# A change to a kernel

A Trainium2 kernel in Tile. Each change is traced through the code before it is run; then its result is given, and at the end why.

## The inputs

From the reference program:

~~~python
D_MODEL = 1024
BATCH = 1
SEQ = 4096
DEPTH = 1
CHUNK = 64
N_MIXERS = 2
N_POOL_LAYERS = (DEPTH + N_MIXERS - 1) // N_MIXERS
N_GLA_LAYERS = DEPTH // N_MIXERS
POOL_WIDTH = D_MODEL
POOL_WINDOWS = (2, 4, 8, 16)
POOL_GROUPS = len(POOL_WINDOWS)
POOL_GROUP_DIM = POOL_WIDTH // POOL_GROUPS
GLA_HEADS = 4
GLA_KEY_WIDTH = D_MODEL // 2
GLA_VALUE_WIDTH = D_MODEL
GLA_HEAD_K = GLA_KEY_WIDTH // GLA_HEADS
GLA_HEAD_V = GLA_VALUE_WIDTH // GLA_HEADS
GLA_GATE_RANK = 16
GLA_GATE_NORMALIZER = 16.0
GLA_IN_WIDTH = 2 * GLA_KEY_WIDTH + 2 * GLA_VALUE_WIDTH + GLA_GATE_RANK
RMS_EPS = 1e-6
kernel_name = "hybrid_pool_gla_streaming_trunk"
_drawn_inputs = setup_inputs
def setup_inputs(seed: int = 0) -> dict:
    key = jax.random.key(seed)
    ks = jax.random.split(key, 16)
    nrm = jax.random.normal
    f32 = jnp.float32
    NP, NG = N_POOL_LAYERS, N_GLA_LAYERS
    return {
        "x": nrm(ks[0], (BATCH, SEQ, D_MODEL), f32),
        "norm_w": 1.0 + 0.02 * nrm(ks[1], (DEPTH, D_MODEL), f32),
        "pool_in_w": nrm(ks[2], (NP, D_MODEL, 2 * POOL_WIDTH), f32) * D_MODEL ** -0.5,
        "pool_group_w": nrm(ks[3], (NP, POOL_GROUPS, POOL_GROUP_DIM, POOL_GROUP_DIM), f32) * POOL_GROUP_DIM ** -0.5,
        "pool_group_b": 0.02 * nrm(ks[4], (NP, POOL_GROUPS, POOL_GROUP_DIM), f32),
        "pool_scale": 1.0 + 0.1 * nrm(ks[5], (NP, POOL_WIDTH), f32),
        "pool_out_w": nrm(ks[6], (NP, POOL_WIDTH, D_MODEL), f32) * POOL_WIDTH ** -0.5,
        "gla_in_w": nrm(ks[7], (NG, D_MODEL, GLA_IN_WIDTH), f32) * D_MODEL ** -0.5,
        "gla_gk_w": nrm(ks[8], (NG, GLA_GATE_RANK, GLA_KEY_WIDTH), f32) * GLA_GATE_RANK ** -0.5,
        "gla_gk_b": 0.02 * nrm(ks[9], (NG, GLA_KEY_WIDTH), f32),
        "gla_head_norm_w": 1.0 + 0.02 * nrm(ks[10], (NG, GLA_HEAD_V), f32),
        "gla_out_w": nrm(ks[11], (NG, GLA_VALUE_WIDTH, D_MODEL), f32) * GLA_VALUE_WIDTH ** -0.5,
        "final_norm_w": 1.0 + 0.02 * nrm(ks[12], (D_MODEL,), f32),
    }
def setup_inputs(seed=0):
    import zlib
    import numpy as np
    out = dict(_drawn_inputs(seed))
    spreads = {}
    factors = {'norm_w': 3.958, 'pool_group_b': 5.392, 'final_norm_w': 2.888}
    for name, (base, spread) in spreads.items():
        noise = np.random.default_rng([zlib.crc32(name.encode()), seed]).standard_normal(out[name].shape)
        drawn = base * np.exp(spread * noise) if base else spread * noise
        out[name] = __import__('jax').numpy.asarray(drawn.astype(out[name].dtype))
    for name, factor in factors.items():
        out[name] = (out[name] * factor).astype(out[name].dtype)
    return out
~~~

## The kernel

This version passes the check below.

~~~python
from collections import deque
from contextlib import ExitStack
import numpy as np
import concourse.bass as bass
import concourse.tile as tile
from concourse import mybir
from concourse._compat import with_exitstack
F32 = mybir.dt.float32
F32R = mybir.dt.float32r
AF = mybir.ActivationFunctionType
ALU = mybir.AluOpType
P = 128
D = 1024
S = 4096
H = 512
TB = 1024
NB = S // TB
NK = D // P
TO = 512
NBO = S // TO
TH = TO // 2
HIST = 16
NS = 11
NV = 8
EPS = 1e-6
P1, P2, P3, P4, P5, P6, P7 = range(1, 8)
ORDER_IN = (P1, P2, P6, P7, P5, P4, P3)
ORDER_OUT = (P1, P7, P6, P2, P5, P4, P3)
class Slots:
    clock = 0
    def __init__(self, tiles):
        self.free = deque((0, t) for t in tiles)
        self.used = {}
    def age(self):
        return self.free[0][0] if self.free else float("inf")
    def take(self, view):
        _, t = self.free.popleft()
        ap = view(t)
        self.used[id(ap)] = (ap, t)
        return ap
    def give(self, ap):
        _, t = self.used.pop(id(ap))
        Slots.clock += 1
        self.free.append((Slots.clock, t))
@with_exitstack
def kernel_body(
    ctx: ExitStack,
    tc: tile.TileContext,
    x: bass.AP,
    xt: bass.AP,
    in_w: bass.AP,
    wut: bass.AP,
    group_w: bass.AP,
    cols: bass.AP,
    inv_count: bass.AP,
    eye: bass.AP,
    out_w: bass.AP,
    final_w: bass.AP,
    out: bass.AP,
):
    nc = tc.nc
    const = ctx.enter_context(tc.tile_pool(name="const", bufs=1))
    mem = ctx.enter_context(tc.tile_pool(name="mem", bufs=1))
    small = ctx.enter_context(tc.tile_pool(name="small", bufs=2))
    psum = ctx.enter_context(tc.tile_pool(name="psum", bufs=1, space=bass.MemoryType.PSUM))
    dram = ctx.enter_context(tc.tile_pool(name="dram", bufs=1, space=bass.MemoryType.DRAM))
    banks = [psum.tile([P, H], F32, tag=f"bank{i}", name=f"bank{i}") for i in range(8)]
    def new_w(i):
        return [
            mem.tile([P, 2, 2, H], F32R, tag=f"w{i}_{h}", name=f"w{i}_{h}") for h in range(2)
        ]
    w = {i: new_w(i) for i in (P1, P2, P6, P7)}
    ops = [mem.tile([P, 4 * H], F32R, tag=f"op{i}", name=f"op{i}") for i in range(4)]
    st = Slots([mem.tile([P, D], F32, tag=f"st{i}", name=f"st{i}") for i in range(NS)])
    vt = Slots(
        [mem.tile([P, 2 * (HIST + H)], F32, tag=f"vt{i}", name=f"vt{i}") for i in range(NV)]
    )
    def unused_w(*products):
        tiles = [
            mem.tile([P, 4 * H], F32, tag=f"w{i}_{h}", name=f"early{i}_{h}")
            for i in products for h in range(2)
        ]
        return Slots([t[:, j * D : (j + 1) * D] for t in tiles for j in range(2)])
    early, early5 = unused_w(P4, P3), unused_w(P5)
    keep = [3]
    def take(pattern="p (a b) -> p a b", pool=None, **sizes):
        sizes = sizes or {"a": 2}
        if pool is None:
            spare = len(vt.free) > keep[0] or not st.free
            pool = vt if spare and vt.age() < st.age() else st
        return pool.take(lambda t: t[:, 0:D].rearrange(pattern, **sizes))
    def take_v():
        return vt.take(lambda t: t.rearrange("p (a b) -> p a b", a=2))
    def give(ap):
        next(p for p in (st, vt, early, early5) if id(ap) in p.used).give(ap)
    def add(dst, a, b):
        nc.vector.tensor_tensor(out=dst, in0=a, in1=b, op=ALU.add)
    def sub(dst, a, b):
        nc.vector.tensor_tensor(out=dst, in0=a, in1=b, op=ALU.subtract)
    def mul(dst, a, b):
        nc.vector.tensor_tensor(out=dst, in0=a, in1=b, op=ALU.mult)
    def copy(dst, src, func=AF.Copy):
        nc.scalar.activation(dst, src, func)
    def split(dst, src):
        copy(dst[:, 0], src)
        sub(dst[:, 1], src, dst[:, 0].bitcast(F32))
    colt = const.tile([P, 24], F32, name="colt")
    norm_c = [colt[:, k : k + 1] for k in range(NK)]
    bias_c = [colt[:, 8 + k : 9 + k] for k in range(NK)]
    scale_c = [colt[:, 16 + k : 17 + k] for k in range(NK)]
    invt = const.tile([P, 4, HIST], F32, name="invt")
    tails = const.tile([P, 2, 2, HIST], F32, name="tails")
    wvd = [dram.tile([P, 2, H], F32, name=f"wvd{k}") for k in range(4)]
    wbd = {
        i: [dram.tile([P, 2, H], F32, name=f"wbd{i}_{h}") for h in range(2)]
        for i in range(P1, P7 + 1)
    }
    wod = {
        i: [dram.tile([P, 2, H], F32, name=f"wod{i}_{h}") for h in range(2)]
        for i in range(P1, P7 + 1)
    }
    sd = [
        {
            i: [dram.tile([P, 2, H], F32, name=f"sd{b}_{i}_{h}") for h in range(2)]
            for i in (P1, P2, P7, P4)
        }
        for b in range(NB)
    ]
    yd = [dram.tile([P, NK, TO], F32, name=f"yd{b}") for b in range(NBO)]
    rd = [[dram.tile([1, H], F32, name=f"rd{b}_{t}") for t in range(2)] for b in range(NB)]
    def rsqrt(dst, tmp, ms):
        nc.scalar.activation(tmp, ms, AF.Sqrt)
        nc.vector.reciprocal(out=dst, in_=tmp)
        mul(tmp, dst, ms)
        mul(tmp, tmp, dst)
        nc.vector.tensor_scalar(
            out=tmp, in0=tmp, scalar1=-0.5, scalar2=1.5, op0=ALU.mult, op1=ALU.add
        )
        mul(dst, dst, tmp)
    def load_rows(mat, k, c):
        u = take()
        nc.sync.dma_start(
            out=u, in_=mat[k * P : (k + 2) * P, c : c + H].rearrange("(t p) c -> p t c", p=P)
        )
        return u
    def copy_scaled(dst, u, c):
        nc.scalar.activation(dst[:, 0], u, AF.Copy, scale=c)
        nc.vector.scalar_tensor_tensor(
            out=dst[:, 1], in0=u, scalar=c, in1=dst[:, 0].bitcast(F32),
            op0=ALU.mult, op1=ALU.subtract,
        )
    def scale_rows(u, cs):
        for j in range(2):
            nc.scalar.activation(u[:, j], u[:, j], AF.Copy, scale=cs[j])
    def split_scaled(dst, u, cs):
        for j in range(2):
            copy_scaled(dst[:, :, j], u[:, j], cs[j])
    def combine(b11, b21, b12, b22):
        sub(b12, b22, b12)
        add(b11, b12, b11)
        sub(b21, b21, b11)
        t1 = take()
        sub(t1, b22, b11)
        return {P6: b11, P7: b12, P5: t1, P4: b21, P3: b22}
    def pair(cs, h, kh):
        k = 4 * kh + 2 * h
        return cs[k : k + 2]
    def store_weights(dst, h, b11, b21, b12, b22):
        nc.sync.dma_start(out=dst[P1][h], in_=b11)
        nc.sync.dma_start(out=dst[P2][h], in_=b21)
        for i, u in combine(b11, b21, b12, b22).items():
            nc.sync.dma_start(out=dst[i][h], in_=u)
            give(u)
    def make_wb(h):
        g0 = load_rows(in_w, 2 * h, D + H)
        g1 = load_rows(in_w, 4 + 2 * h, D + H)
        v0, v1 = take(), take()
        nc.sync.dma_start(out=v0, in_=wvd[h])
        nc.sync.dma_start(out=v1, in_=wvd[2 + h])
        scale_rows(g0, pair(norm_c, h, 0))
        scale_rows(g1, pair(norm_c, h, 1))
        store_weights(wbd, h, g0, g1, v0, v1)
    def make_wo(h):
        us = {}
        for n in range(2):
            for kh in range(2):
                us[kh, n] = load_rows(out_w, 4 * kh + 2 * h, n * H)
                scale_rows(us[kh, n], pair(scale_c, h, kh))
        store_weights(wod, h, us[0, 0], us[1, 0], us[0, 1], us[1, 1])
    def load_w(src, i):
        for h in range(2):
            u = take()
            nc.sync.dma_start(out=u, in_=src[i][h])
            split(w[i][h], u)
            give(u)
    def load_group_w(q):
        g = take("p (t c) -> p t c", early, t=4)
        for j in range(2):
            c = slice(2 * j, 2 * j + 2)
            nc.sync.dma_start(
                out=g[:, c, :], in_=group_w[2 * q + j].rearrange("(t p) c -> p t c", p=P)
            )
        return g
    def load_wut(q, k, pool):
        r = take("p (k t c) -> p k t c", pool, k=2, t=4)
        nc.sync.dma_start(out=r, in_=wut[q, k : k + 2].rearrange("k p t c -> p k t c"))
        return r
    def fold(q, k, g, r, ps2, o):
        for kk in range(2):
            for j in range(2):
                for t in range(2):
                    mm = nc.tensor.matmul(
                        ps2[kk][:, j * 256 : (j + 1) * 256],
                        r[:, kk, 2 * j + t, :],
                        g[:, 2 * j + t, :],
                        start=(t == 0),
                        stop=(t == 1),
                    )
            with tc.high_priority():
                nc.scalar.activation(o[:, kk], ps2[kk], AF.Copy, scale=norm_c[k + kk])
        give(r)
        return mm
    sums, held = {}, {}
    def load_row(b, half, j, pool=None):
        row = b * TB + (1 - half) * H
        rows = x[row : row + H, :].rearrange("(p j) d -> p j d", j=4)
        u = take("p (a b) -> p a b", pool, a=1)
        nc.sync.dma_start(out=u[:, 0], in_=rows[:, j, :])
        held[b, half, j] = u
    def square_row(b, half, j):
        if j == 0:
            sums[b, half] = small.tile([P, 4], F32, tag="ss", name=f"ss{b}_{half}")
        u = held.pop((b, half, j))
        nc.scalar.activation(
            u[:, 0], u[:, 0], AF.Square, accum_out=sums[b, half][:, j : j + 1]
        )
        give(u)
    def stats(b, half):
        ms = small.tile([P, 4], F32, tag="ms", name=f"ms{b}_{half}")
        nc.vector.tensor_scalar(
            out=ms, in0=sums[b, half], scalar1=1.0 / D, scalar2=EPS, op0=ALU.mult, op1=ALU.add
        )
        tmp = small.tile([P, 4], F32, tag="tmp", name=f"tmp{b}_{half}")
        rs = small.tile([P, 4], F32, tag="rs", name=f"rs{b}_{half}")
        rsqrt(rs, tmp, ms)
        return rs
    def store_rs(b, half, rs):
        nc.sync.dma_start(out=rd[b][half][0].rearrange("(p j) -> p j", j=4), in_=rs)
    def spread_rs(half, rs, after):
        hl = small.tile([P, 2, 4], F32R, tag="hl", name=f"hl{half}")
        split(hl, rs)
        r = w[P7][0]
        for s in range(2):
            nc.vector.tensor_tensor(
                out=r[:, s, 0].rearrange("p (a j) -> p a j", j=4),
                in0=ident.rearrange("p a b -> p (a b)")[:, 0:P].unsqueeze(2).to_broadcast([P, P, 4]),
                in1=hl[:, s].bitcast(F32).unsqueeze(1).to_broadcast([P, P, 4]),
                op=ALU.mult,
            )
        with tc.issue_after(after):
            for s in range(2):
                nc.tensor.matmul(
                    banks[7], ones, r[:, s, 0], start=s == 0, stop=s == 1, skip_group_check=True
                )
        if half == 0:
            rstd[0] = take()
        copy(rstd[0][:, half], banks[7])
    rstd = {}
    def load_rstd(b, half):
        if half == 0:
            rstd[b] = take()
        nc.sync.dma_start(out=rstd[b][:, half], in_=rd[b][half][0].partition_broadcast(P))
    def normalize(b, half, u):
        mul(u, u, rstd[b][:, half].unsqueeze(1).to_broadcast([P, 2, H]))
    xs = [{} for _ in range(NB)]
    turn = [0]
    def next_op(pattern, **sizes):
        t = ops[turn[0] % 4]
        turn[0] += 1
        return t.rearrange(pattern, **sizes)
    def split_halves(us, saved=None):
        ts = []
        for h, u in enumerate(us):
            t = next_op("p (s a b) -> p s a b", s=2, a=2)
            split(t, u)
            if saved is not None:
                nc.scalar.dma_start(out=saved[h], in_=u)
            ts.append(t)
        return ts
    def load_x(b, half, kh):
        us = []
        for h in range(2):
            u = take()
            k = 4 * kh + 2 * h
            nc.sync.dma_start(out=u, in_=xt[2 * b + 1 - half, :, k : k + 2, :])
            us.append(u)
        return us
    def load_saved(b, i):
        us = []
        for h in range(2):
            u = take()
            nc.sync.dma_start(out=u, in_=sd[b][i][h])
            us.append(u)
        return us
    def load_in(q, b, i):
        s = xs[b]
        if i == P1:
            s["11"] = load_saved(b, P1) if q else load_x(b, 0, 0)
        elif i == P2:
            s["12"] = load_saved(b, P2) if q else load_x(b, 0, 1)
        elif i == P6:
            s["21"] = load_saved(b, P7) if q else load_x(b, 1, 0)
            s["22"] = load_saved(b, P4) if q else load_x(b, 1, 1)
    def form_in(q, b, i):
        s = xs[b]
        if i in (P1, P2):
            if q == 0 and b > 0:
                for u in s["11" if i == P1 else "12"]:
                    normalize(b, 0, u)
        elif i == P6:
            s["2"] = [take(pool=early if q == 0 and b == 0 else None) for _ in range(2)]
            for h in range(2):
                if q == 0:
                    sub(s["21"][h], s["11"][h], s["21"][h])
                sub(s["2"][h], s["22"][h], s["21"][h])
        elif i == P5:
            for h in range(2):
                add(s["11"][h], s["2"][h], s["11"][h])
            for u in s.pop("2"):
                give(u)
    def normalize_a2(b):
        for h in range(2):
            normalize(b, 1, xs[b]["21"][h])
            normalize(b, 1, xs[b]["22"][h])
        if b > 0:
            give(rstd.pop(b))
    def split_in(q, b, i):
        s = xs[b]
        key = {P1: "11", P2: "12", P6: "2", P7: "21", P5: "11", P4: "22", P3: "12"}[i]
        raw = q == 0 and b == 0
        unsaved = q == 1 or raw and i in (P1, P2)
        t = split_halves(s[key], None if unsaved else sd[b].get(i))
        if i == P6 and not raw:
            form_s4(b)
        if i not in (P1, P2, P6):
            for u in s.pop(key):
                give(u)
        return t
    def form_s4(b):
        for u, s2 in zip(xs[b]["12"], xs[b]["2"]):
            sub(u, u, s2)
    last_mm = [None]
    def mm3(ps, lt, r, start, stop):
        for n, (a, b) in enumerate(((lt[0], r[0]), (lt[0], r[1]), (lt[1], r[0]))):
            last_mm[0] = nc.tensor.matmul(
                ps, a, b, start=start and n == 0, stop=stop and n == 2, skip_group_check=True
            )
    bank_of = {P1: "x", P2: "x", P6: "y", P5: "y", P3: "y", P7: "v", P4: "v"}
    def product_in(i, t, sets, by_bank):
        ps = sets[bank_of[i]]
        halves = [(h, ct) for h in range(2) for ct in range(4)]
        if by_bank:
            halves = [(h, ct) for ct in range(4) for h in range(2)]
        for h, ct in halves:
            c = slice(ct * P, (ct + 1) * P)
            for kk in range(2):
                mm3(
                    ps[ct],
                    (w[i][h][:, 0, kk, c], w[i][h][:, 1, kk, c]),
                    (t[h][:, 0, kk], t[h][:, 1, kk]),
                    i in (P1, P7) and h == 0 and kk == 0,
                    h == 1 and kk == 1,
                )
    def product_out(i, t, sets):
        ps = sets[bank_of[i]]
        for j in range(2):
            c = slice(j * P, (j + 1) * P)
            for k in range(4):
                wk = w[i][k // 2]
                mm3(
                    ps[j],
                    (t[:, 0, k, c], t[:, 1, k, c]),
                    (wk[:, 0, k % 2], wk[:, 1, k % 2]),
                    i in (P1, P7) and k == 0,
                    k == 3,
                )
    def pool(b, q, half, vs, sgs):
        first = b == 0 and half == 1
        last = b == NB - 1 and half == 0
        end = HIST + H
        for g in range(2):
            grp = 2 * q + g
            win = 2 << grp
            v, sg = vs[g], sgs[g]
            if first:
                nc.vector.memset(v[:, :, 0:HIST], 0.0)
                if win == 2:
                    copy(v[:, :, HIST - 1 : HIST], v[:, :, HIST : HIST + 1])
            else:
                copy(v[:, :, 0:HIST], tails[:, g])
            if not last:
                copy(tails[:, g], v[:, :, H:])
            s = take_v()
            at = HIST
            if win == 2:
                sub(s[:, :, at:], v[:, :, at - 1 : end - 1], v[:, :, at:])
            else:
                lo = HIST - (win - 2)
                add(s[:, :, lo:], v[:, :, lo:end], v[:, :, lo - 1 : end - 1])
                n = 2
                while n < win:
                    lo = HIST - (win - 2 * n)
                    size = end - lo
                    a = at - HIST + lo
                    add(s[:, :, a - n : a - n + size], s[:, :, a : a + size],
                        s[:, :, a - n : a - n + size])
                    at -= n
                    n *= 2
                if first:
                    mul(
                        s[:, :, at : at + HIST], s[:, :, at : at + HIST],
                        invt[:, grp].unsqueeze(1).to_broadcast([P, 2, HIST]),
                    )
                nc.vector.scalar_tensor_tensor(
                    out=s[:, :, at : at + H], in0=s[:, :, at : at + H], scalar=1.0 / win,
                    in1=v[:, :, HIST:], op0=ALU.mult, op1=ALU.subtract,
                )
            for j in range(2):
                nc.vector.scalar_tensor_tensor(
                    out=sg[:, j], in0=s[:, j, at : at + H], scalar=bias_c[2 * grp + j],
                    in1=sg[:, j], op0=ALU.add, op1=ALU.mult,
                )
            nc.sync.dma_start(
                out=yd[2 * b + 1 - half][:, 2 * grp : 2 * grp + 2, :], in_=sg
            )
            give(v)
            give(s)
            give(sg)
    ev = {}
    def cells(us, lo=0):
        return [us[c // 2][:, c % 2, lo:] for c in range(4)]
    def evict_in(b, q, i, sets):
        ps = sets[bank_of[i]]
        raw = q == 0 and b == 0
        if i == P1:
            if raw:
                ev["21"] = [take() for _ in range(2)]
                for c, u in enumerate(cells(ev["21"])):
                    copy(u, ps[c])
            else:
                for c in range(4):
                    copy(sets["y"][c], ps[c])
        elif i == P2:
            ev["11"] = [take() for _ in range(2)]
            for c, u in enumerate(cells(ev["11"])):
                if raw:
                    mul(u, ps[c], rstd[b][:, 0])
                else:
                    copy(u, ps[c], AF.Silu)
            if raw:
                for u in ev["11"]:
                    copy(u, u, AF.Silu)
        elif i == P6:
            if not raw:
                ev["21"] = [take() for _ in range(2)]
            for c, u in enumerate(cells(ev["21"])):
                copy(u, ps[c])
        elif i == P7:
            ev["22"] = [take_v() for _ in range(2)]
            for c, u in enumerate(cells(ev["22"], HIST)):
                copy(u, ps[c])
        elif i == P5:
            for c, u in enumerate(cells(ev["22"], HIST)):
                add(u, ps[c], u)
        elif i == P4:
            for c, u in enumerate(cells(ev["21"])):
                add(u, ps[c], u)
            for u in ev["21"]:
                copy(u, u, AF.Silu)
        else:
            ev["12"] = [take_v() for _ in range(2)]
            for c, u in enumerate(cells(ev["12"], HIST)):
                copy(u, ps[c])
    oxs = [{} for _ in range(NBO)]
    hs = [{} for _ in range(NBO)]
    def load_y(b, half, kh):
        u = take("p (a b) -> p a b", a=4)
        t = (1 - half) * TH
        nc.sync.dma_start(out=u, in_=yd[b][:, 4 * kh : 4 * kh + 4, t : t + TH])
        return u
    def load_h(b, half):
        for j in range(2):
            u = take("p (a b) -> p a b", a=2)
            r = b * TO + (1 - half) * TH + j * P
            nc.sync.dma_start(out=u.rearrange("p a b -> p (a b)"), in_=x[r : r + P, :])
            hs[b][half, j] = u
    def load_o(b, i):
        s = oxs[b]
        if i == P1:
            s["11"] = load_y(b, 0, 0)
        elif i == P7:
            s["21"] = load_y(b, 1, 0)
        elif i == P6:
            s["22"] = load_y(b, 1, 1)
        elif i == P2:
            s["12"] = load_y(b, 0, 1)
            load_h(b, 1)
        elif i == P5:
            load_h(b, 0)
    def split_o(b, i):
        s = oxs[b]
        t = next_op("p (s a b) -> p s a b", s=2, a=4)
        if i == P7:
            s["3"] = take("p (a b) -> p a b", a=4)
            sub(s["3"], s["11"], s["21"])
        elif i == P6:
            add(s["21"], s["21"], s["22"])
            sub(s["11"], s["21"], s["11"])
        elif i == P3:
            sub(s["12"], s["12"], s["11"])
            give(s.pop("11"))
        key = {P1: "11", P7: "3", P6: "11", P2: "12", P5: "21", P4: "22", P3: "12"}[i]
        split(t, s[key])
        if i not in (P1, P6, P2):
            give(s.pop(key))
        return t
    fw = []
    def mean_square(b, half, ss, tag=""):
        n = ss.shape[1]
        ms = small.tile([P, n], F32, tag="ms", name=f"oms{b}_{half}{tag}")
        nc.vector.tensor_scalar(
            out=ms, in0=ss, scalar1=1.0 / D, scalar2=EPS, op0=ALU.mult, op1=ALU.add
        )
        return ms
    def inverse(b, half, ms, tag=""):
        n = ms.shape[1]
        tmp = small.tile([P, n], F32, tag="tmp", name=f"otmp{b}_{half}{tag}")
        rs = small.tile([P, n], F32, tag="rs", name=f"ors{b}_{half}{tag}")
        rsqrt(rs, tmp, ms)
        return rs
    def row_of(b, half, j):
        r = b * TO + (1 - half) * TH + j * P
        return slice(r, r + P)
    def finish(b, half):
        ss = small.tile([P, 2], F32, tag="ss", name=f"oss{b}_{half}")
        us = [hs[b].pop((half, j)) for j in range(2)]
        for j in range(2):
            junk = take("p (a b) -> p a b", a=2)
            nc.scalar.activation(junk, us[j], AF.Square, accum_out=ss[:, j : j + 1])
            give(junk)
        rs = inverse(b, half, mean_square(b, half, ss))
        for j in range(2):
            nc.vector.scalar_tensor_tensor(
                out=us[j], in0=us[j], scalar=rs[:, j : j + 1], in1=fw[0],
                op0=ALU.mult, op1=ALU.mult,
            )
            nc.sync.dma_start(
                out=out[row_of(b, half, j), :], in_=us[j].rearrange("p a b -> p (a b)")
            )
            give(us[j])
    left = {}
    def start_last(b):
        ss = small.tile([P, 2], F32, tag="ss", name=f"lss{b}")
        junk = take()
        for j in range(2):
            u = hs[b][0, j][:, 0]
            nc.scalar.activation(junk[:, j], u, AF.Square, accum_out=ss[:, j : j + 1])
            mul(u, u, fw[0][:, 0])
        left["ms"] = mean_square(b, 0, ss, "l")
        left["junk"] = junk
    def finish_last(b, j):
        u, ms, junk = hs[b].pop((0, j)), left["ms"], left["junk"]
        ss = small.tile([P, 1], F32, tag="ss", name=f"rss{b}_{j}")
        nc.scalar.activation(junk[:, j], u[:, 1], AF.Square, accum_out=ss)
        nc.vector.tensor_scalar(
            out=ss, in0=ss, scalar1=1.0 / D, scalar2=ms[:, j : j + 1], op0=ALU.mult, op1=ALU.add
        )
        rs = inverse(b, 0, ss, f"r{j}")
        rows = row_of(b, 0, j)
        nc.scalar.activation(u[:, 0], u[:, 0], AF.Copy, scale=rs)
        nc.sync.dma_start(out=out[rows, :H], in_=u[:, 0])
        nc.vector.scalar_tensor_tensor(
            out=u[:, 1], in0=u[:, 1], scalar=rs, in1=fw[0][:, 1], op0=ALU.mult, op1=ALU.mult
        )
        nc.sync.dma_start(out=out[rows, H:], in_=u[:, 1])
    def evict_o(b, i, sets):
        ps = sets[bank_of[i]]
        final = b == NBO - 1
        for j in range(2):
            if i == P1:
                copy(sets["y"][j], ps[j])
                continue
            half, n = {P7: (1, 1), P6: (1, 0), P2: (0, 0), P5: (1, 1), P4: (1, 0), P3: (0, 1)}[i]
            u = hs[b][half, j][:, n]
            add(u, ps[j], u)
            if i == P3 and final:
                finish_last(b, j)
        if i == P2 and final:
            start_last(b)
        if i == P4:
            finish(b, 1)
        elif i == P3 and not final:
            finish(b, 0)
    steps = [("a", b, i) for b in range(NB) for i in ORDER_IN]
    steps += [("b", b, i) for b in range(NB) for i in ORDER_IN]
    steps += [("o", b, i) for b in range(NBO) for i in ORDER_OUT]
    split_up = {}
    def step(n):
        return steps[n] if n < len(steps) else (None, 0, 0)
    def load(n):
        kind, b, i = step(n)
        if kind == "o":
            load_o(b, i)
        elif kind:
            load_in(kind == "b", b, i)
    def form(n):
        kind, b, i = step(n)
        if kind in ("a", "b"):
            form_in(kind == "b", b, i)
    def split_step(n):
        kind, b, i = step(n)
        if kind == "o":
            split_up[n] = split_o(b, i)
        elif kind:
            split_up[n] = split_in(kind == "b", b, i)
    def sets_of(kind, b):
        if kind == "o":
            r = 3 * b
            p = [banks[2 * ((r + j) % 4) : 2 * ((r + j) % 4) + 2] for j in range(3)]
            return {"x": p[0], "v": p[1], "y": p[2]}
        return {"x": banks[0:4], "v": banks[0:4], "y": banks[4:8]}
    def run(n):
        kind, b, i = steps[n]
        sets = sets_of(kind, b)
        if kind == "o":
            product_out(i, split_up.pop(n), sets)
            evict_o(b, i, sets)
        else:
            product_in(i, split_up.pop(n), sets, i == P1)
            if n == 1:
                return
            evict_in(b, 0 if kind == "a" else 1, i, sets)
    pending = []
    def pool_later(n):
        kind, b, i = steps[n]
        if i == P4:
            args = (b, 0 if kind == "a" else 1, 1, ev.pop("22"), ev.pop("21"))
            wait = 0 if kind == "a" else 1 if b < NB - 1 else 2
        elif i == P3:
            args = (b, 0 if kind == "a" else 1, 0, ev.pop("12"), ev.pop("11"))
            wait = 1 if kind == "a" else 2 if b < NB - 1 else 5
        else:
            return
        pending.append((n + wait, args))
    def pool_due(n):
        while pending and pending[0][0] <= n:
            pool(*pending.pop(0)[1])
    warm = ops[3][:, 0:H]
    nc.vector.memset(warm.bitcast(F32), 0.0)
    for c in range(12):
        nc.tensor.matmul(
            banks[4 + c % 4], warm[:, 0:P], warm, start=True, stop=True, skip_group_check=True
        )
    nc.scalar.dma_start(out=colt, in_=cols)
    xs[0]["11"] = [take() for _ in range(2)]
    g0 = [take() for _ in range(2)]
    first = [next_op("p (s a b) -> p s a b", s=2, a=2) for _ in range(2)]
    for k in range(4):
        h, kk = divmod(k, 2)
        with tc.high_priority():
            nc.sync.dma_start(out=xs[0]["11"][h][:, kk], in_=xt[1, :, k, :])
            nc.scalar.dma_start(out=g0[h][:, kk], in_=in_w[k * P : (k + 1) * P, D : D + H])
    for k in range(4):
        h, kk = divmod(k, 2)
        split(first[h][:, :, kk], xs[0]["11"][h][:, kk])
        copy_scaled(w[P1][h][:, :, kk], g0[h][:, kk], norm_c[k])
        for ct in range(4):
            c = slice(ct * P, (ct + 1) * P)
            wk = w[P1][h]
            mm3(
                banks[ct], (wk[:, 0, kk, c], wk[:, 1, kk, c]),
                (first[h][:, 0, kk], first[h][:, 1, kk]), k == 0, k == 3,
            )
    load(1)
    g1 = [load_rows(in_w, 4 + 2 * h, D) for h in range(2)]
    ident = take(pool=early)
    nc.sync.dma_start(out=ident.rearrange("p a b -> p (a b)")[:, 0:P], in_=eye)
    ones = w[P7][1][:, 0, 0, 0:P]
    nc.vector.memset(ones.bitcast(F32), 1.0)
    with tc.high_priority():
        evict_in(0, 0, P1, sets_of("a", 0))
    split_step(1)
    for h in range(2):
        split_scaled(w[P2][h], g1[h], pair(norm_c, h, 1))
    for j in range(4):
        load_row(0, 0, j)
    chunks = [(h, 2 * h, 4 + 2 * h) for h in range(2)]
    gw = load_group_w(0)
    ru = {(0, 0): [load_wut(0, k, early5) for k in chunks[0][1:]]}
    for j in range(4):
        square_row(0, 0, j)
    rs = stats(0, 0)
    for j in range(4):
        load_row(0, 1, j)
    ru[0, 1] = [load_wut(0, k, early5) for k in chunks[1][1:]]
    run(1)
    spread_rs(0, rs, last_mm[0].ins)
    for j in range(4):
        square_row(0, 1, j)
    rs = stats(0, 1)
    load(2)
    gw1 = load_group_w(1)
    for h in range(2):
        scale_rows(g0[h], pair(norm_c, h, 0))
    evict_in(0, 0, P2, sets_of("a", 0))
    for u in cells(ev["21"]):
        mul(u, u, rstd[0][:, 0])
    for u in xs[0]["11"]:
        normalize(0, 0, u)
    v0, v1 = [None] * 2, [None] * 2
    for h, ka, kb in chunks:
        v0[h], v1[h] = take(pool=early), take()
        mm = fold(0, ka, gw, ru[0, h][0], banks[4:6], v0[h])
        if h == 1:
            spread_rs(1, rs, mm.ins)
            give(ident)
            normalize_a2(0)
        fold(0, kb, gw, ru[0, h][1], banks[6:8], v1[h])
        sub(v0[h], v1[h], v0[h])
        add(g0[h], v0[h], g0[h])
        split(w[P6][h], g0[h])
    give(gw)
    gw = gw1
    form(2)
    for h, *ks in chunks:
        for m, k in enumerate(ks):
            r = load_wut(1, k, early if h == 0 else early5)
            o = take(pool=early5)
            fold(1, k, gw, r, banks[4 + 2 * m : 6 + 2 * m], o)
            nc.sync.dma_start(out=wvd[2 * m + h], in_=o)
            give(o)
    give(gw)
    prime = w[P1][0]
    for c in range(4):
        nc.tensor.matmul(
            banks[4 + c], prime[:, 0, 0, 0:P], prime[:, 0, 0], start=True, stop=True,
            skip_group_check=True,
        )
        copy(banks[4 + c], cells(ev["21"])[c])
    split_step(2)
    for h in range(2):
        split(w[P7][h], v0[h])
        give(v0[h])
    nc.sync.dma_start(out=invt, in_=inv_count)
    nc.scalar.activation(colt[:, 8:10], colt[:, 8:10], AF.Copy, scale=2.0)
    nc.scalar.activation(colt[:, 16:18], colt[:, 16:18], AF.Copy, scale=0.5)
    def rest_of_first(n):
        i = ORDER_IN[n]
        if i == P6:
            for h in range(2):
                normalize(0, 0, xs[0]["12"][h])
                nc.sync.dma_start(out=sd[0][P1][h], in_=xs[0]["11"][h])
                nc.sync.dma_start(out=sd[0][P2][h], in_=xs[0]["12"][h])
            give(rstd.pop(0))
            form_s4(0)
            w[P5] = new_w(P5)
            for h in range(2):
                scale_rows(g1[h], pair(norm_c, h, 1))
                t1 = take(pool=early)
                sub(t1, v1[h], g0[h])
                sub(g1[h], g1[h], g0[h])
                split(w[P5][h], t1)
                give(t1)
                give(g0[h])
        elif i == P7:
            w[P4] = new_w(P4)
            for h in range(2):
                split(w[P4][h], g1[h])
                give(g1[h])
        elif i == P5:
            w[P3] = new_w(P3)
            for h in range(2):
                split(w[P3][h], v1[h])
                give(v1[h])
    at = {"load": 2, "split": 2}
    def advance(what, n, f, reach):
        while at[what] + 1 < len(steps) and at[what] + 1 <= n + reach(*steps[at[what] + 1]):
            at[what] += 1
            f(at[what])
    def load_reach(kind, b, i):
        return 3 if kind == "a" and i == P6 else 4 if kind == "o" else 3
    def split_reach(kind, b, i):
        return 2 if kind == "o" and (b, i) != (0, P1) else 1
    def row_plan(b):
        if b == 0:
            return (
                {P6: range(4), P7: (4, 5), P5: (6, 7)},
                {P7: range(4), P5: (4, 5), P4: (6, 7)},
            )
        return (
            {P1: (0, 1), P2: (2, 3), P6: (4, 5), P7: (6, 7)},
            {P6: (0, 1), P7: (2, 3), P5: (4, 5), P4: (6, 7)},
        )
    scales = {}
    for n in range(2, len(steps)):
        kind, b, i = steps[n]
        ahead = kind == "a" and b + 1 < NB
        keep[0] = 5 if kind == "b" and b == NB - 1 else 3
        advance("load", n, load, load_reach)
        if ahead:
            rows, squares = row_plan(b)
            for half, rs in scales.items():
                store_rs(b + 1, half, rs)
                load_rstd(b + 1, half)
            scales.clear()
            for j in squares.get(i, ()):
                square_row(b + 1, j // 4, j % 4)
                if j % 4 == 3:
                    scales[j // 4] = stats(b + 1, j // 4)
            for j in rows.get(i, ()):
                load_row(b + 1, j // 4, j % 4, early if b == 0 and i == P6 else None)
        if kind == "a" and b == 0:
            rest_of_first(n)
        if kind == "a" and b > 0 and i == P1:
            normalize_a2(b)
        form(n + 2)
        advance("split", n, split_step, split_reach)
        pool_due(n)
        run(n)
        if kind in ("a", "b"):
            pool_later(n)
            if kind == "a":
                pool_due(n)
            if b == NB - 1:
                load_w(wbd if kind == "a" else wod, i)
            if i == P5:
                if kind == "a" and b in (1, 2):
                    make_wb(b - 1)
                elif kind == "b" and b in (1, 2):
                    make_wo(b - 1)
            if kind == "b" and b == NB - 1 and i == P3:
                f = take("p (a b) -> p a b", a=2)
                nc.sync.dma_start(
                    out=f.rearrange("p a b -> p (a b)"), in_=final_w.partition_broadcast(P)
                )
                fw.append(f)
def kernel(**inputs):
    import concourse.bacc as bacc
    from concourse.bass_utils import run_bass_kernel_spmd
    x = np.ascontiguousarray(inputs["x"][0])
    in_w = inputs["pool_in_w"][0]
    group_w = np.ascontiguousarray(inputs["pool_group_w"][0])
    def by_part(v):
        return np.ascontiguousarray(v).reshape(NK, P).T
    wut = in_w[:, :D].T.reshape(2, 4, P, NK, P).transpose(0, 3, 2, 1, 4)
    cols = np.concatenate(
        [
            by_part(inputs["norm_w"][0]),
            by_part(inputs["pool_group_b"][0].reshape(-1)),
            by_part(inputs["pool_scale"][0]),
        ],
        axis=1,
    )
    inv = np.array(
        [[(2 << g) / min(t + 1, 2 << g) for t in range(HIST)] for g in range(4)], np.float32
    )
    given = {
        "x": x,
        "xt": x.reshape(S // H, H, NK, P).transpose(0, 3, 2, 1),
        "in_w": in_w,
        "wut": wut,
        "group_w": group_w,
        "cols": cols,
        "inv_count": np.broadcast_to(inv, (P, 4, HIST)),
        "eye": np.eye(P, dtype=np.float32),
        "out_w": inputs["pool_out_w"][0],
        "final_w": inputs["final_norm_w"],
    }
    nc = bacc.Bacc(
        "TRN2", target_bir_lowering=False, num_devices=1, dynamic_dma_scratch_size=1024
    )
    arrays, args = {}, []
    for name, a in given.items():
        a = np.ascontiguousarray(a)
        arrays[f"in_{name}"] = a
        args.append(
            nc.dram_tensor(f"in_{name}", a.shape, mybir.dt.from_np(a.dtype), kind="ExternalInput").ap()
        )
    args.append(nc.dram_tensor("out_0", (S, D), F32, kind="ExternalOutput").ap())
    with tile.TileContext(nc) as tc:
        kernel_body(tc, *args)
    r = run_bass_kernel_spmd(nc, [arrays], core_ids=[0])
    return r.results[0]["out_0"].reshape(1, S, D)
~~~

## The check

Each version is built for the chip and then run in the instruction-level simulator with its race detector on. The run must end, and the outputs must be finite and agree with the reference within bounds. A version can fail by a data race, a semaphore race, a deadlock, NaN or inf, wrong values, a read of memory that it has not written, or a refusal by the build. The simulator fills memory that was never written with NaN and refuses most reads of bytes that still belong to an earlier tile. Tile gives a tile its slot at its first write; tiles of one tag take their slots in the order in which the code first writes them, while other ready work may be reordered; a deadlock over slots is found when the kernel is built.

## Change 1, to the kernel above

~~~diff
--- before.py
+++ after.py
@@ -201,25 +201,27 @@
                 out=g[:, c, :], in_=group_w[2 * q + j].rearrange("(t p) c -> p t c", p=P)
             )
         return g
-    def load_wut(q, k, pool):
-        r = take("p (k t c) -> p k t c", pool, k=2, t=4)
-        nc.sync.dma_start(out=r, in_=wut[q, k : k + 2].rearrange("k p t c -> p k t c"))
+    def load_wut(q, k, by=2):
+        r = take("p (k t c) -> p k t c", early5, k=2, t=4)
+        for kk in range(0, 2, by):
+            nc.sync.dma_start(
+                out=r[:, kk : kk + by],
+                in_=wut[q, k + kk : k + kk + by].rearrange("k p t c -> p k t c"),
+            )
         return r
     def fold(q, k, g, r, ps2, o):
         for kk in range(2):
             for j in range(2):
                 for t in range(2):
-                    mm = nc.tensor.matmul(
+                    nc.tensor.matmul(
                         ps2[kk][:, j * 256 : (j + 1) * 256],
                         r[:, kk, 2 * j + t, :],
                         g[:, 2 * j + t, :],
                         start=(t == 0),
                         stop=(t == 1),
                     )
-            with tc.high_priority():
-                nc.scalar.activation(o[:, kk], ps2[kk], AF.Copy, scale=norm_c[k + kk])
+            nc.scalar.activation(o[:, kk], ps2[kk], AF.Copy, scale=norm_c[k + kk])
         give(r)
-        return mm
     sums, held = {}, {}
     def load_row(b, half, j, pool=None):
         row = b * TB + (1 - half) * H
@@ -246,7 +248,7 @@
         return rs
     def store_rs(b, half, rs):
         nc.sync.dma_start(out=rd[b][half][0].rearrange("(p j) -> p j", j=4), in_=rs)
-    def spread_rs(half, rs, after):
+    def spread_rs(half, rs):
         hl = small.tile([P, 2, 4], F32R, tag="hl", name=f"hl{half}")
         split(hl, rs)
         r = w[P7][0]
@@ -257,11 +259,10 @@
                 in1=hl[:, s].bitcast(F32).unsqueeze(1).to_broadcast([P, P, 4]),
                 op=ALU.mult,
             )
-        with tc.issue_after(after):
-            for s in range(2):
-                nc.tensor.matmul(
-                    banks[7], ones, r[:, s, 0], start=s == 0, stop=s == 1, skip_group_check=True
-                )
+        for s in range(2):
+            nc.tensor.matmul(
+                banks[7], ones, r[:, s, 0], start=s == 0, stop=s == 1, skip_group_check=True
+            )
         if half == 0:
             rstd[0] = take()
         copy(rstd[0][:, half], banks[7])
@@ -314,7 +315,7 @@
     def form_in(q, b, i):
         s = xs[b]
         if i in (P1, P2):
-            if q == 0 and b > 0:
+            if q == 0:
                 for u in s["11" if i == P1 else "12"]:
                     normalize(b, 0, u)
         elif i == P6:
@@ -332,15 +333,12 @@
         for h in range(2):
             normalize(b, 1, xs[b]["21"][h])
             normalize(b, 1, xs[b]["22"][h])
-        if b > 0:
-            give(rstd.pop(b))
+        give(rstd.pop(b))
     def split_in(q, b, i):
         s = xs[b]
         key = {P1: "11", P2: "12", P6: "2", P7: "21", P5: "11", P4: "22", P3: "12"}[i]
-        raw = q == 0 and b == 0
-        unsaved = q == 1 or raw and i in (P1, P2)
-        t = split_halves(s[key], None if unsaved else sd[b].get(i))
-        if i == P6 and not raw:
+        t = split_halves(s[key], None if q else sd[b].get(i))
+        if i == P6:
             form_s4(b)
         if i not in (P1, P2, P6):
             for u in s.pop(key):
@@ -349,19 +347,20 @@
     def form_s4(b):
         for u, s2 in zip(xs[b]["12"], xs[b]["2"]):
             sub(u, u, s2)
-    last_mm = [None]
     def mm3(ps, lt, r, start, stop):
         for n, (a, b) in enumerate(((lt[0], r[0]), (lt[0], r[1]), (lt[1], r[0]))):
-            last_mm[0] = nc.tensor.matmul(
+            nc.tensor.matmul(
                 ps, a, b, start=start and n == 0, stop=stop and n == 2, skip_group_check=True
             )
     bank_of = {P1: "x", P2: "x", P6: "y", P5: "y", P3: "y", P7: "v", P4: "v"}
-    def product_in(i, t, sets, by_bank):
+    def product_in(i, t, sets, by_bank, between=None):
         ps = sets[bank_of[i]]
         halves = [(h, ct) for h in range(2) for ct in range(4)]
         if by_bank:
             halves = [(h, ct) for ct in range(4) for h in range(2)]
-        for h, ct in halves:
+        for n, (h, ct) in enumerate(halves):
+            if n == 4 and between:
+                between()
             c = slice(ct * P, (ct + 1) * P)
             for kk in range(2):
                 mm3(
@@ -441,28 +440,15 @@
         return [us[c // 2][:, c % 2, lo:] for c in range(4)]
     def evict_in(b, q, i, sets):
         ps = sets[bank_of[i]]
-        raw = q == 0 and b == 0
         if i == P1:
-            if raw:
-                ev["21"] = [take() for _ in range(2)]
-                for c, u in enumerate(cells(ev["21"])):
-                    copy(u, ps[c])
-            else:
-                for c in range(4):
-                    copy(sets["y"][c], ps[c])
+            for c in range(4):
+                copy(sets["y"][c], ps[c])
         elif i == P2:
             ev["11"] = [take() for _ in range(2)]
             for c, u in enumerate(cells(ev["11"])):
-                if raw:
-                    mul(u, ps[c], rstd[b][:, 0])
-                else:
-                    copy(u, ps[c], AF.Silu)
-            if raw:
-                for u in ev["11"]:
-                    copy(u, u, AF.Silu)
+                copy(u, ps[c], AF.Silu)
         elif i == P6:
-            if not raw:
-                ev["21"] = [take() for _ in range(2)]
+            ev["21"] = [take() for _ in range(2)]
             for c, u in enumerate(cells(ev["21"])):
                 copy(u, ps[c])
         elif i == P7:
@@ -629,16 +615,14 @@
             p = [banks[2 * ((r + j) % 4) : 2 * ((r + j) % 4) + 2] for j in range(3)]
             return {"x": p[0], "v": p[1], "y": p[2]}
         return {"x": banks[0:4], "v": banks[0:4], "y": banks[4:8]}
-    def run(n):
+    def run(n, between=None):
         kind, b, i = steps[n]
         sets = sets_of(kind, b)
         if kind == "o":
             product_out(i, split_up.pop(n), sets)
             evict_o(b, i, sets)
         else:
-            product_in(i, split_up.pop(n), sets, i == P1)
-            if n == 1:
-                return
+            product_in(i, split_up.pop(n), sets, i == P1, between)
             evict_in(b, 0 if kind == "a" else 1, i, sets)
     pending = []
     def pool_later(n):
@@ -657,96 +641,86 @@
             pool(*pending.pop(0)[1])
     warm = ops[3][:, 0:H]
     nc.vector.memset(warm.bitcast(F32), 0.0)
-    for c in range(12):
+    for c in range(14):
         nc.tensor.matmul(
             banks[4 + c % 4], warm[:, 0:P], warm, start=True, stop=True, skip_group_check=True
         )
     nc.scalar.dma_start(out=colt, in_=cols)
-    xs[0]["11"] = [take() for _ in range(2)]
-    g0 = [take() for _ in range(2)]
-    first = [next_op("p (s a b) -> p s a b", s=2, a=2) for _ in range(2)]
-    for k in range(4):
-        h, kk = divmod(k, 2)
-        with tc.high_priority():
-            nc.sync.dma_start(out=xs[0]["11"][h][:, kk], in_=xt[1, :, k, :])
-            nc.scalar.dma_start(out=g0[h][:, kk], in_=in_w[k * P : (k + 1) * P, D : D + H])
-    for k in range(4):
-        h, kk = divmod(k, 2)
-        split(first[h][:, :, kk], xs[0]["11"][h][:, kk])
-        copy_scaled(w[P1][h][:, :, kk], g0[h][:, kk], norm_c[k])
-        for ct in range(4):
-            c = slice(ct * P, (ct + 1) * P)
-            wk = w[P1][h]
-            mm3(
-                banks[ct], (wk[:, 0, kk, c], wk[:, 1, kk, c]),
-                (first[h][:, 0, kk], first[h][:, 1, kk]), k == 0, k == 3,
-            )
+    ones = w[P7][1][:, 0, 0, 0:P]
+    nc.vector.memset(ones.bitcast(F32), 1.0)
+    chunks = [(h, k) for h in range(2) for k in (2 * h, 4 + 2 * h)]
+    gw, ru, g0 = [None] * 2, {}, []
+    gw[0] = load_group_w(0)
+    ru[0, 0] = load_wut(0, 0, by=1)
+    ru[0, 4] = load_wut(0, 4)
+    g0.append(load_rows(in_w, 0, D))
+    ru[0, 2] = load_wut(0, 2)
+    g0.append(load_rows(in_w, 2, D))
+    load_row(0, 0, 0)
+    load_row(0, 0, 1)
+    ru[0, 6] = load_wut(0, 6)
+    load_row(0, 0, 2)
+    load_row(0, 0, 3)
+    ident = take(pool=early)
+    nc.sync.dma_start(out=ident.rearrange("p a b -> p (a b)")[:, 0:P], in_=eye)
+    gw[1] = load_group_w(1)
+    v0, v1 = [None] * 2, [None] * 2
+    for n, (h, k) in enumerate(chunks):
+        if k < 4:
+            o = v0[h] = take(pool=early)
+        else:
+            o = v1[h] = take()
+        fold(0, k, gw[0], ru[0, k], banks[2 * (n % 2) : 2 * (n % 2) + 2], o)
+        if n == 0:
+            ru[1, 0] = load_wut(1, 0)
+            load(0)
+        elif n == 1:
+            for hh in range(2):
+                split_scaled(w[P1][hh], g0[hh], pair(norm_c, hh, 0))
+        elif n == 2:
+            for j in range(4):
+                square_row(0, 0, j)
+            rs = stats(0, 0)
+    give(gw[0])
+    for h, k in chunks[1:]:
+        ru[1, k] = load_wut(1, k)
+    for j in range(4):
+        load_row(0, 1, j, early if j < 2 else None)
     load(1)
     g1 = [load_rows(in_w, 4 + 2 * h, D) for h in range(2)]
-    ident = take(pool=early)
-    nc.sync.dma_start(out=ident.rearrange("p a b -> p (a b)")[:, 0:P], in_=eye)
-    ones = w[P7][1][:, 0, 0, 0:P]
-    nc.vector.memset(ones.bitcast(F32), 1.0)
-    with tc.high_priority():
-        evict_in(0, 0, P1, sets_of("a", 0))
+    def second_side(h):
+        sub(v0[h], v1[h], v0[h])
+        for j, c in enumerate(pair(norm_c, h, 0)):
+            nc.vector.scalar_tensor_tensor(
+                out=g0[h][:, j], in0=g0[h][:, j], scalar=c, in1=v0[h][:, j],
+                op0=ALU.mult, op1=ALU.add,
+            )
+        split(w[P6][h], g0[h])
+    for n, (h, k) in enumerate(chunks):
+        o = take(pool=early)
+        fold(1, k, gw[1], ru[1, k], banks[2 * (n % 2) : 2 * (n % 2) + 2], o)
+        nc.sync.dma_start(out=wvd[k // 2], in_=o)
+        give(o)
+        if n == 0:
+            spread_rs(0, rs)
+            form(0)
+            split_step(0)
+            second_side(0)
+    give(gw[1])
+    load(2)
+    for j in range(4):
+        square_row(0, 1, j)
+    rs = stats(0, 1)
+    run(0, lambda: spread_rs(1, rs))
+    give(ident)
+    form(1)
     split_step(1)
     for h in range(2):
         split_scaled(w[P2][h], g1[h], pair(norm_c, h, 1))
-    for j in range(4):
-        load_row(0, 0, j)
-    chunks = [(h, 2 * h, 4 + 2 * h) for h in range(2)]
-    gw = load_group_w(0)
-    ru = {(0, 0): [load_wut(0, k, early5) for k in chunks[0][1:]]}
-    for j in range(4):
-        square_row(0, 0, j)
-    rs = stats(0, 0)
-    for j in range(4):
-        load_row(0, 1, j)
-    ru[0, 1] = [load_wut(0, k, early5) for k in chunks[1][1:]]
+    second_side(1)
+    normalize_a2(0)
+    form(2)
     run(1)
-    spread_rs(0, rs, last_mm[0].ins)
-    for j in range(4):
-        square_row(0, 1, j)
-    rs = stats(0, 1)
-    load(2)
-    gw1 = load_group_w(1)
-    for h in range(2):
-        scale_rows(g0[h], pair(norm_c, h, 0))
-    evict_in(0, 0, P2, sets_of("a", 0))
-    for u in cells(ev["21"]):
-        mul(u, u, rstd[0][:, 0])
-    for u in xs[0]["11"]:
-        normalize(0, 0, u)
-    v0, v1 = [None] * 2, [None] * 2
-    for h, ka, kb in chunks:
-        v0[h], v1[h] = take(pool=early), take()
-        mm = fold(0, ka, gw, ru[0, h][0], banks[4:6], v0[h])
-        if h == 1:
-            spread_rs(1, rs, mm.ins)
-            give(ident)
-            normalize_a2(0)
-        fold(0, kb, gw, ru[0, h][1], banks[6:8], v1[h])
-        sub(v0[h], v1[h], v0[h])
-        add(g0[h], v0[h], g0[h])
-        split(w[P6][h], g0[h])
-    give(gw)
-    gw = gw1
-    form(2)
-    for h, *ks in chunks:
-        for m, k in enumerate(ks):
-            r = load_wut(1, k, early if h == 0 else early5)
-            o = take(pool=early5)
-            fold(1, k, gw, r, banks[4 + 2 * m : 6 + 2 * m], o)
-            nc.sync.dma_start(out=wvd[2 * m + h], in_=o)
-            give(o)
-    give(gw)
-    prime = w[P1][0]
-    for c in range(4):
-        nc.tensor.matmul(
-            banks[4 + c], prime[:, 0, 0, 0:P], prime[:, 0, 0], start=True, stop=True,
-            skip_group_check=True,
-        )
-        copy(banks[4 + c], cells(ev["21"])[c])
     split_step(2)
     for h in range(2):
         split(w[P7][h], v0[h])
@@ -757,20 +731,17 @@
     def rest_of_first(n):
         i = ORDER_IN[n]
         if i == P6:
-            for h in range(2):
-                normalize(0, 0, xs[0]["12"][h])
-                nc.sync.dma_start(out=sd[0][P1][h], in_=xs[0]["11"][h])
-                nc.sync.dma_start(out=sd[0][P2][h], in_=xs[0]["12"][h])
-            give(rstd.pop(0))
-            form_s4(0)
             w[P5] = new_w(P5)
             for h in range(2):
-                scale_rows(g1[h], pair(norm_c, h, 1))
                 t1 = take(pool=early)
                 sub(t1, v1[h], g0[h])
-                sub(g1[h], g1[h], g0[h])
                 split(w[P5][h], t1)
                 give(t1)
+                for j, c in enumerate(pair(norm_c, h, 1)):
+                    nc.vector.scalar_tensor_tensor(
+                        out=g1[h][:, j], in0=g1[h][:, j], scalar=c, in1=g0[h][:, j],
+                        op0=ALU.mult, op1=ALU.subtract,
+                    )
                 give(g0[h])
         elif i == P7:
             w[P4] = new_w(P4)
~~~

### Trace

1. The hunks in order.
- `load_wut` always takes from `early5`; `by=1` splits one load in two. `fold` loses its priority block and return value.
- `spread_rs` loses `issue_after` on its `banks[7]` matmuls.
- `form_in`, `normalize_a2`, `split_in`: block 0 is treated like later blocks (normalize, give `rstd`, save to `sd`, `form_s4`).
- `mm3` drops `last_mm`; `product_in` gains a `between` call at n = 4.
- `evict_in` drops the raw path: P1 copies banks 0..3 into banks 4..7.
- `run` passes `between` and evicts at n = 1.
- Prologue: 14 warm matmuls, folds on banks 0..3, `second_side`, `spread_rs(1)` inside `run(0)`; the `prime` matmuls on banks 4..7 are removed.
- `rest_of_first` forms `g1` with one `scalar_tensor_tensor`.

2. Do the Python slot lists run dry? `early5` has 4 slots. `ru[0,0]`, `ru[0,4]`, `ru[0,2]`, `ru[0,6]` take 4. The first fold gives one and `ru[1,0]` takes it; three more folds give 3, taken by `ru[1,4]`, `ru[1,2]`, `ru[1,6]`. All return before `new_w(P5)`.
`early` has 8: `gw[0]`, `ident`, `gw[1]`, two `v0` make 5; `give(gw[0])` 4; two rows 6; `o` 7, given back. After `give(gw[1])`, the squares and `give(ident)` it holds 2; `s["2"]` makes 4; `v0` returns; the four rows at P6 make 6 and `t1` 7.
`st` (11) plus `vt` (8; `take` draws on both): `g0` 2, rows 4, `v1[0]` 1, `11` 2 make 9; squares 5; `v1[1]` 6; rows 8; `12` 10; `g1` 12; `rstd` 13; `load(2)` 17; squares 15; `rstd` given 14; `ev["11"]` 16. At n = 2, `ev["21"]` 18, `g0` given first, so 16. Every list stays within its size.

3. Are the folds right? `chunks` is (0,0), (0,4), (1,2), (1,6); banks alternate 0:2, 2:4. k<4 goes to `v0[h]`, else `v1[h]`, as before. `wvd[k // 2]` gives 0, 2, 1, 3, which equals the old `2*m+h` and what `make_wb` reads (`wvd[h]`, `wvd[2 + h]`). Within a bank, group j = 0 stops before j = 1 starts; the second start clears bits, not data, so columns 0:256 survive.

4. Weight algebra. `second_side` computes `v0 = v1 - v0`, `g0 = g0*c + v0`, the old scale-then-add. `split_scaled(w[P1])` reads raw `g0` earlier in program order. In `rest_of_first`, `g1*c - g0` equals the old two lines, and `t1 = v1 - g0` is kept. Pointer scalars and both inputs start at partition 0, all SBUF fp32, legal for VectorE. `norm_c` is columns 0..7 of `colt`, untouched by the later rescales.

5. Normalisation order. `spread_rs(0, rs)` writes `rstd[0][:, 0]`; `form(0)` normalizes `11`, `split_step(0)` saves it to `sd[0][P1]`. `form(1)` normalizes `12` and `split_step(1)` saves it. `spread_rs(1)` writes half 1 before `normalize_a2(0)`, which gives `rstd`; nothing uses `rstd[0]` later. `form(2)` then `split_step(2)` run `form_s4`. `ops` turns: 0,1 for step 0, 2,3 for step 1, 0,1 for step 2 after `run(0)`. `ones` and `r` in `w[P7]` are overwritten by the P7 weights only after both spreads. Each first read has its writer.

6. The seed on banks 4..7. P6 uses set "y" with `start` false (`i in (P1, P7)` only), so it must add onto the ScalarE copy `copy(sets["y"][c], ps[c])`. The Trainium skill, page "PSUM — Partial Sum Buffer", states that engine writes leave the written-bits alone, and that a matmul without the first flag adds only where the bit is set. With `prime` gone, which matmuls set them? The warm loop: c = 0..13 writes `banks[4 + c % 4]`, output 128 partitions by 512 columns, `start=True`: all bits set on banks 4..7. The folds, which formerly left half of each bank clear, now use banks 0..3. `spread_rs` on `banks[7]`: `ones` is 128 by 128, `r[:, s, 0]` has 512 columns, so its start clears the bank and sets all 512 columns again. The bits on all four banks are set when P6 begins, provided no start lands after the seed.

7. Can a `spread_rs` matmul land on bank 7 after the seed, now that `issue_after` is gone? Program order is: spread 1 matmuls write bank 7, `copy(rstd[0][:, half], banks[7])` reads it, then `evict_in` P1 writes it, then P6 adds. Tile tracks these write-read-write dependencies on one tile, so the seed waits on the `rstd` copy, which waits on the matmuls. `issue_after` added only a queue-order edge without data meaning. Spread 1 waits on spread 0's copy in the same way.

8. Does `between` disturb P1? With `by_bank`, n = 4 is (h 0, ct 2): banks 0 and 1 are complete, banks 2 and 3 not started, and the spread touches bank 7 alone. P1 starts each bank at h = 0, kk = 0 with a 512-column write, resetting what the folds left. P2 adds on banks 0..3 after the P1 eviction read, and its eviction applies `Silu` as in later blocks.

9. Slots of `bufs=1` tags shared by `early` tiles and weights. Tags `w5_h` pass from `early5` to `w[P5]` after the second folds; all readers precede the first write of `w[P5]` in program order. Tags `w4_h`, `w3_h`: `w[P4]` is first written at n = 3, while `early` may still hold `s["2"]`, given at `form(4)` during n = 2, and the rows of block 1, squared at n = 3 before `rest_of_first`. `t1` is given at n = 2. No `early` take follows. Each of the four `early` tiles gets written: the first seven takes (`gw[0]`, `ident`, `gw[1]`, two `v0`, two rows) cover slots 0..6, so both tags hold their early tile first. No cycle forms.

10. `small` tags have 2 slots. `rs0_0` is read in spread 0, `rs0_1` in spread 1, and `hl0`, `hl1` fit both slots; `ss0_0` is consumed by `stats` before `ss0_1` appears. A third `rs` comes at n = 3, after both readers.

11. Space: no tile is added; pools keep their shapes. The `by=1` DMA slices one `k` on each side, with partition outermost and 512-byte runs.

12. Weighing. No certain fault was found. The riskiest new access is P6 of block 0 adding onto the seed in banks 4..7 without `prime`; it is closed by the warm loop's full-width `start=True` matmuls, the folds' move to `banks[2 * (n % 2) : 2 * (n % 2) + 2]`, and the full-width spread on `banks[7]`. A residual risk lies in slot scheduling at build. The forecast is a pass.

Verdict before the run: it passes the check (chance of passing: 85 in 100).

### Result

The version passed the check.

## Why change 1 passed

A near version deadlocked:

~~~text
DeadlockException: Deadlock detected!
Tile w3_1_710 (needed by I-713, InstActivation from kernel.py::103) is waiting for a slot of tag 'w3_1' (without tag= or offset=, a tile's tag is its name) of pool 'mem' (bufs=1); all of that tag's slots are held by early3_1_111.
Tile w5_0_549 (needed by I-552, InstActivation from kernel.py::103) is waiting for a slot of tag 'w5_0' (without tag= or offset=, a tile's tag is its name) of pool 'mem' (bufs=1); all of that tag's slots are held by early5_0_112.
If the tiles on a line above must be live at the same time, raise bufs= for their tag or give some of them another tag.
  line 861, in kernel: with tile.TileContext(nc) as tc:
~~~

From that version to this one:

~~~diff
--- before.py
+++ after.py
@@ -82,5 +82,5 @@
         ]
         return Slots([t[:, j * D : (j + 1) * D] for t in tiles for j in range(2)])
-    early = unused_w(P4, P3, P5)
+    early, early5 = unused_w(P4, P3), unused_w(P5)
     keep = [3]
     def take(pattern="p (a b) -> p a b", pool=None, **sizes):
@@ -93,5 +93,5 @@
         return vt.take(lambda t: t.rearrange("p (a b) -> p a b", a=2))
     def give(ap):
-        next(p for p in (st, vt, early) if id(ap) in p.used).give(ap)
+        next(p for p in (st, vt, early, early5) if id(ap) in p.used).give(ap)
     def add(dst, a, b):
         nc.vector.tensor_tensor(out=dst, in0=a, in1=b, op=ALU.add)
@@ -203,5 +203,5 @@
         return g
     def load_wut(q, k, by=2):
-        r = take("p (k t c) -> p k t c", early, k=2, t=4)
+        r = take("p (k t c) -> p k t c", early5, k=2, t=4)
         for kk in range(0, 2, by):
             nc.sync.dma_start(
@@ -665,14 +665,15 @@
     nc.sync.dma_start(out=ident.rearrange("p a b -> p (a b)")[:, 0:P], in_=eye)
     gw[1] = load_group_w(1)
-    ru[1, 0] = load_wut(1, 0)
-    load(0)
     v0, v1 = [None] * 2, [None] * 2
     for n, (h, k) in enumerate(chunks):
         if k < 4:
-            o = v0[h] = take()
+            o = v0[h] = take(pool=early)
         else:
-            o = v1[h] = take(pool=early)
+            o = v1[h] = take()
         fold(0, k, gw[0], ru[0, k], banks[2 * (n % 2) : 2 * (n % 2) + 2], o)
-        if n == 1:
+        if n == 0:
+            ru[1, 0] = load_wut(1, 0)
+            load(0)
+        elif n == 1:
             for hh in range(2):
                 split_scaled(w[P1][hh], g0[hh], pair(norm_c, hh, 0))
@@ -777,5 +778,4 @@
         ahead = kind == "a" and b + 1 < NB
         keep[0] = 5 if kind == "b" and b == NB - 1 else 3
-        print(n,steps[n],'st',len(st.free),'vt',len(vt.free),'early',len(early.free),flush=True)
         advance("load", n, load, load_reach)
         if ahead:
~~~

The easiest place to break is the handover of the `bufs=1` tags `w{i}_{h}` from the early tiles to `new_w`. The rule comes from the message: a weight tile waits for its tag's only slot while the early tile holds it.

In the near version one list of 12 slots served all takes from the early tiles. A hand count (not run) gives the layout. Eight takes fill slots 0..7, so `v1[h] = take(pool=early)` gets slots 8 and 9, both in `early5_0`. The first `t1` later gets slot 6, in `early3_1`.

`split(w[P5][h], t1)` at h = 0 writes `w5_0` and waits for `early5_0`. A last reader of that tile is `split(w[P3][h], v1[h])` at h = 1. That split writes `w3_1` and waits for `early3_1`, which the first split has yet to read. The `copy` in each split is the first write of its weight tile, so these are the activations I-552 and I-713; the tile names match the message.

Here `o = v1[h] = take()` keeps the long-lived `v1` out of the early tiles. `v0` lives there instead and is given back after `split(w[P7][h], v0[h])`. `early5` holds only `load_wut` tiles, whose last readers are the folds. `t1` falls in slots 3 and 4 of `early`, never under a `w5` tag. Whether one of these edits alone suffices is not run.

The trace in hindsight. Step 9 decided it: every reader of an early tile precedes the first write of the weight tile on its tag, and step 2 had counted `v1` outside `early`. Step 12 ranked the PSUM seed first and left slot scheduling as residual; the clean build settles that doubt.

Step 2, "`g0` given first, so 16", is false: `split_step(3)` also gives both `21` tiles before `run(2)`, so 16 − 2 − 2 + 2 = 14.

Step 11, "512-byte runs", is false: `t` and `c` are contiguous on both sides, 4 × 128 fp32 = 2048 bytes.

The seed argument of step 6 rests on the Trainium skill, page "PSUM — Partial Sum Buffer"; the simulator pass does not settle it for the chip.

To carry over. When scratch views borrow the `bufs=1` tag of a tile that is written later, run the free list by hand to find which tag each long-lived view lands in. Check that its last reader does not itself wait, directly or through a second tag, on the later tile's first write.
